# A change to a kernel

A Trainium2 kernel in Tile. Each change is traced through the code before it is run; then its result is given, and at the end why.

## The inputs

From the reference program:

~~~python
D_MODEL = 1024
BATCH = 1
SEQ = 512
DEPTH = 1
CHUNK = 128
A_GROUPS = 8
A_WIDTH = 1024
A_GROUP_DIM = A_WIDTH // A_GROUPS
N_HEADS = 8
N_KV_HEADS = 2
HEAD_DIM = 128
IDX_HEADS = 8
IDX_DIM = 64
TOPK_MAX = 256
Q_BLOCK = 128
ROPE_THETA = 500000.0
ROT_DIM = HEAD_DIM // 4
IDX_ROT_DIM = IDX_DIM // 4
D_FF = -(-8 * D_MODEL // (3 * 256)) * 256
EPS = 1e-6
NEG_INF = -1e30
IN_SIZES = (A_WIDTH, A_WIDTH, N_HEADS * HEAD_DIM, N_KV_HEADS * HEAD_DIM,
            N_KV_HEADS * HEAD_DIM, IDX_HEADS * IDX_DIM, IDX_DIM, IDX_HEADS,
            D_MODEL, D_MODEL)
IN_COLS = sum(IN_SIZES)
kernel_name = "hybrid_gated_gmlp_dsa_block"
_drawn_inputs = setup_inputs
def setup_inputs(seed: int = 0) -> dict:
    key = jax.random.key(seed)
    ks = jax.random.split(key, 24)
    f32 = jnp.float32
    nrm = lambda k_, shape, scale: jax.random.normal(k_, shape, f32) * scale
    d = D_MODEL
    x = jax.random.normal(ks[0], (BATCH, SEQ, d), f32)
    c = jax.random.normal(ks[1], (BATCH, d), f32)
    offset = jax.random.randint(ks[2], (BATCH, 1), 0, 1024, dtype=jnp.int32)
    positions = offset + jnp.arange(SEQ, dtype=jnp.int32)[None, :]
    return {
        "x": x,
        "c": c,
        "positions": positions,
        "w_ada": nrm(ks[3], (DEPTH, d, 6 * d), 0.5 * d ** -0.5),
        "b_ada": nrm(ks[4], (DEPTH, 6 * d), 0.02),
        "norm1_g": 1.0 + nrm(ks[5], (DEPTH, d), 0.02),
        "w_in": nrm(ks[6], (DEPTH, d, IN_COLS), d ** -0.5),
        "gmlp_ln_g": 1.0 + nrm(ks[7], (DEPTH, A_WIDTH), 0.02),
        "gmlp_ln_b": nrm(ks[8], (DEPTH, A_WIDTH), 0.02),
        "gmlp_w_s": nrm(ks[9], (DEPTH, A_GROUPS, CHUNK, CHUNK), 0.5 * CHUNK ** -0.5),
        "gmlp_b_s": 1.0 + nrm(ks[10], (DEPTH, A_GROUPS, CHUNK), 0.02),
        "idx_k_ln_g": 1.0 + nrm(ks[11], (DEPTH, IDX_DIM), 0.02),
        "idx_k_ln_b": nrm(ks[12], (DEPTH, IDX_DIM), 0.02),
        "w_proj_a": nrm(ks[13], (DEPTH, A_WIDTH, d), A_WIDTH ** -0.5),
        "w_proj_b": nrm(ks[14], (DEPTH, N_HEADS * HEAD_DIM, d), (N_HEADS * HEAD_DIM) ** -0.5),
        "w_out": nrm(ks[15], (DEPTH, d, d), d ** -0.5),
        "norm2_g": 1.0 + nrm(ks[16], (DEPTH, d), 0.02),
        "w_ffn_in": nrm(ks[17], (DEPTH, d, 2 * D_FF), d ** -0.5),
        "w_ffn_out": nrm(ks[18], (DEPTH, D_FF, d), D_FF ** -0.5),
        "final_norm_g": 1.0 + nrm(ks[19], (d,), 0.02),
    }
def setup_inputs(seed=0):
    import zlib
    import numpy as np
    out = dict(_drawn_inputs(seed))
    spreads = {}
    factors = {'b_ada': 2.858,
     'norm1_g': 8.0,
     'gmlp_ln_g': 8.0,
     'gmlp_ln_b': 8.0,
     'gmlp_b_s': 8.0,
     'idx_k_ln_g': 8.0,
     'idx_k_ln_b': 8.0,
     'norm2_g': 8.0,
     'final_norm_g': 2.837}
    for name, (base, spread) in spreads.items():
        noise = np.random.default_rng([zlib.crc32(name.encode()), seed]).standard_normal(out[name].shape)
        drawn = base * np.exp(spread * noise) if base else spread * noise
        out[name] = __import__('jax').numpy.asarray(drawn.astype(out[name].dtype))
    for name, factor in factors.items():
        out[name] = (out[name] * factor).astype(out[name].dtype)
    return out
~~~

## The kernel

This version passes the check below. Parts that the changes do not touch are left out, as marked.

~~~python
import math
from collections import deque
from contextlib import ExitStack
import concourse.bass as bass
import concourse.tile as tile
from concourse import mybir
from concourse._compat import with_exitstack
F32 = mybir.dt.float32
F32R = mybir.dt.float32r
I32 = mybir.dt.int32
AF = mybir.ActivationFunctionType
OP = mybir.AluOpType
AX = mybir.AxisListType
S = 512
D = 1024
DFF = 2816
EPS = 1e-6
MAGIC = 12582912.0
TWO_PI = (6.28125, 0.0019350051879882812, 3.019813448190689e-07, 1.0253131677018246e-11)
FILL = -3.0e38
TAKEN = -3.39e38
NEG = -1e30
@with_exitstack
def block_kernel(ctx: ExitStack, tc: tile.TileContext, x, positions, w_ada, b_ada, w_in,
# ... lines 25 to 27 left out
    T, V, A, P, SY = nc.tensor, nc.vector, nc.scalar, nc.gpsimd, nc.sync
    ctx.enter_context(tc.manual_schedule())
    base = ctx.enter_context(tc.tile_pool(name="base", bufs=1))
    psum = ctx.enter_context(tc.tile_pool(name="psum", bufs=1, space=bass.MemoryType.PSUM))
    x, out = x[0], out[0]
    w_ada, w_in, w_ffn_in, w_ffn_out = w_ada[0], w_in[0], w_ffn_in[0], w_ffn_out[0]
    w_pa, w_pb, w_o = w_proj_a[0], w_proj_b[0], w_out[0]
    def bank(k, name="bank"):
        return psum.tile([128, 512], F32, name=name, tag=f"b{k}", bufs=1)
    def f(ap):
        return ap.bitcast(F32)
    def rows_bcast(vec, n):
        return bass.AP(tensor=vec.tensor, offset=vec.offset, ap=[[0, 128], [1, n]])
    def mm3(o, wl, rl, start, stop, **kw):
        (wh, wlo), (rh, rlo) = wl, rl
        T.matmul(o, wh, rh, start=start, stop=False, **kw)
        T.matmul(o, wh, rlo, start=False, stop=False, **kw)
        T.matmul(o, wlo, rh, start=False, stop=stop, **kw)
    stream, wseq, chunk = [], [], {}
    st = dict(prep=0)
    RAWB = 3
    mrot = [0]
    def add_w(src, kts, c0, n, lo=None, where=None):
        stream.append(dict(kind="w", src=src, kts=kts, c0=c0, n=n, lo=lo or V, where=where))
        wseq.append(len(stream) - 1)
        return len(stream) - 1
    def add_m(dma, fn, early=False, mid=True):
        stream.append(dict(kind="m", fn=fn, dma=dma, early=early, mid=mid and not early))
        return len(stream) - 1
    def issue(i):
# ... lines 58 to 62 left out
        elif e["kind"] == "m" and e["mid"]:
            raw = mid.tile([128, 1024], F32, name="mraw", tag="A2", bufs=1)
        else:
            raw = base.tile([128, 1024], F32, name="raw", tag="raw", bufs=RAWB)
# ... lines 67 to 78 left out
    def prep(i):
# ... lines 80 to 84 left out
        if e["where"] is None:
            hi = base.tile([128, 1024], F32R, name="hi", tag="hi", bufs=3)
            lo = base.tile([128, 1024], F32R, name="lo", tag="lo", bufs=3)
        else:
            t = ffn[0].tile([128, 2, 1024], F32R, name="wx", tag=e["where"], bufs=1)
            hi, lo = t[:, 0], t[:, 1]
        A.activation(hi[:, :m], e["raw"][:, :m], AF.Copy)
        e["lo"].tensor_sub(lo[:, :m], e["raw"][:, :m], f(hi[:, :m]))
        chunk[i] = (e["view"](hi), e["view"](lo))
    def ensure(upto):
        upto = min(upto, len(stream) - 1)
        while True:
            for i in range(st["prep"], min(st["prep"] + 16, len(stream))):
                if "raw" in stream[i]:
                    continue
                if room(i):
                    issue(i)
                elif stream[i]["kind"] == "w" or not stream[i]["mid"]:
                    break
            if st["prep"] > upto:
                break
            prep(st["prep"])
            st["prep"] += 1
    def room(i):
        e = stream[i]
        pend = stream[st["prep"]:i]
        if e["kind"] == "m" and e["early"]:
            return sum(p["kind"] == "m" for p in pend) < 8
        if e["kind"] == "m" and e["mid"]:
            return all(p["kind"] == "w" for p in pend) and len(pend) <= 1
        return sum(p["kind"] == "w" or not (p["early"] or p["mid"]) for p in pend) < RAWB
    def get(i, ahead=2):
        k = wseq.index(i)
        ensure(wseq[min(k + ahead, len(wseq) - 1)])
        return chunk[i]
    cols = base.tile([128, 59], F32, name="cols")
    A.dma_start(cols, small)
# ... lines 122 to 127 left out
    cst = base.tile([128, 256], F32, name="cst")
    ident, triu = cst[:, 0:128], cst[:, 128:256]
    mid_stack = ExitStack()
    mid = mid_stack.enter_context(tc.tile_pool(name="mid", bufs=1))
    ffn = []
    def s2pair(k, dt=F32R, name="s2"):
        return base.tile([128, 2, S], dt, name=f"{name}{k}", tag=f"S2_{k}", bufs=1)
    wa = w_ada.rearrange("(p j) n -> p j n", j=8)
    accw = mid.tile([128, 4, 2, 2, 128], F32, name="accw", tag="P0", bufs=1)
    def mac(o, w, j, first):
        if first:
            V.tensor_scalar(o, w, cs[:, j:j + 1], None, op0=OP.mult)
        else:
            V.scalar_tensor_tensor(o, w, cs[:, j:j + 1], o, op0=OP.mult, op1=OP.add)
    def mod_w(kt):
        ids = []
        for half in range(2):
            def dma(raw, half=half):
                v = raw.rearrange("p (j s n) -> p j s n", j=4, s=2)
                for s in range(2):
                    SY.dma_start(v[:, :, s, :], wa[:, half * 4:half * 4 + 4,
                                 s * D + kt * 128:s * D + (kt + 1) * 128])
            def fn(raw, half=half):
                v = raw.rearrange("p (j s n) -> p j s n", j=4, s=2)
                for j in range(4):
                    mac(accw[:, kt % 4, j % 2], v[:, j], half * 4 + j, half == 0 and j < 2)
                if half:
                    V.tensor_add(accw[:, kt % 4, 0], accw[:, kt % 4, 0], accw[:, kt % 4, 1])
            ids.append(add_m(dma, fn, True))
        return ids
    acc = {}
    def mod_sec(sec):
        for half in range(2):
            for q in range(4):
                def dma(raw, half=half, q=q):
                    v = raw.rearrange("p (j n) -> p j n", j=2)
                    SY.dma_start(v, wa[:, 2 * q:2 * q + 2, sec * D + half * 512:sec * D + (half + 1) * 512])
                def fn(raw, half=half, q=q):
                    if q == 0:
                        acc[sec, half] = base.tile([128, 512], F32, name="acc", tag="acc", bufs=2)
                    v = raw.rearrange("p (j n) -> p j n", j=2)
                    for j in range(2):
                        mac(acc[sec, half], v[:, j], 2 * q + j, q == 0 and j == 0)
                    if q == 3:
                        ah = None
                        if sec in (2, 5):
                            ah = t512("ah", F32R)
                            al = base.tile([128, 512], F32R, name="al", tag="acc", bufs=2)
                            V.tensor_copy(ah, acc[sec, half])
                            V.tensor_sub(al, acc[sec, half], f(ah))
                            acc[sec, half] = al
                        sec_done.append((sec, half, tick[0] + 1, ah))
                yield dma, fn
    def group(src, c0, n=256, K=8, mods=None, pool=False, where=None, nm=1, mraw=True):
        ids = []
        for k0 in range(0, K, 4):
            ids.append(add_w(src, list(range(k0, min(K, k0 + 4))), c0, n,
                             P if pool == 2 or pool and k0 % 8 == 0 else V, where.pop(0) if where else None))
            for _ in range(nm):
                m = next(mods, None) if mods is not None else None
                if m is not None:
                    add_m(*m, mid=mods is mm_ and mraw)
        return ids
    W1M, W1 = [], []
    for kt in range(8):
        W1M.append(mod_w(kt))
        W1.append(add_w(w_in, [kt], ((3072, 256), (3584, 512)), 768, P))
    W_Q = [group(w_in, 2048 + 256 * g) for g in range(2)]
    W_VKI = [add_w(w_in, kts, ((3328, 256), (4096, 72)), 328, P) for kts in ([0, 1, 2], [3, 4, 5], [6, 7])]
    W_Q += [group(w_in, 2048 + 256 * g, pool=g > 2) for g in range(2, 4)]
    def mods_mid():
        for sec in (2, 3, 4):
            yield from mod_sec(sec)
    mm_ = mods_mid()
    W_AV = [group(w_in, 1024 + 256 * g, pool=True) for g in range(4)]
    W_AU = [group(w_in, 256 * g, pool=2) for g in range(4)]
    W_GA, W_PA = [], []
    for g in range(4):
        W_GA.append(group(w_in, 4168 + 256 * g, mods=mm_, pool=2))
        W_PA.append(group(w_pa, 256 * g, mods=mm_, pool=2))
    W_GB = [group(w_in, 5192 + 256 * g, pool=2, mods=mm_, mraw=False) for g in range(4)]
    W_PB = [group(w_pb, 256 * g, pool=True) for g in range(4)]
    W_O = []
    for n_, (g, k0) in enumerate(((0, 0), (1, 0), (2, 0), (0, 4), (1, 4), (2, 4), (3, 0), (3, 4))):
        W_O.append((g, add_w(w_o, list(range(k0, k0 + 4)), 256 * g, 256, P if n_ == 2 else V,
                             f"E{n_ - 3}" if n_ >= 3 else None)))
    mg = mod_sec(5)
    W_F = []
    for g in range(11):
        wh = ["E5", "E6", "E0", "E1"] if g == 0 else None
        mods = mg if g else None
        W_F.append((group(w_ffn_in, 256 * g, mods=mods, where=wh, pool=2 * (g == 0)),
                    group(w_ffn_in, DFF + 256 * g, mods=mods, where=wh)))
    W_FO = [group(w_ffn_out, 256 * g, K=22) for g in range(4)]
    assert next(mm_, None) is None and next(mg, None) is None
    sec_done = []
    tick = [0]
    xt = []
    for i in range(4):
        t = base.tile([128, D], F32, name=f"x{i}", tag=f"X{i}", bufs=1)
        SY.dma_start(t, x[i * 128:(i + 1) * 128, :])
        xt.append(t)
        if i == 0:
            SY.dma_start(cst[:, 0:128], consts[:, 0:128])
        if i in (0, 2):
            issue(W1M[0][i // 2])
    posi = mid.tile([128, 128], I32, name="posi", tag="A0", bufs=1)
    P.dma_start(posi, positions)
    sm = base.tile([128, 64], F32, name="sm")
    mhalf = base.tile([128, 8], F32, name="mhalf")
    ones = mid.tile([128, 128], F32, name="ones", tag="A3", bufs=1)
    onesr = base.tile([128, 128], F32R, name="onesr")
# ... lines 240 to 242 left out
    def t512(name, dt=F32):
        return base.tile([128, 512], dt, name=name, tag="t512", bufs=3)
    def rstd(dst, src, n, scale):
        P.tensor_scalar(dst, src, scale, EPS, op0=OP.mult, op1=OP.add)
        P.tensor_tensor(dst, dst, mhalf[:, :n], op=OP.pow)
    def split(hi, lo, src):
        A.activation(hi, src, AF.Copy)
        V.tensor_sub(lo, src, f(hi))
    R = mid.tile([128, 6, 128], F32, name="ropes", tag="A1", bufs=1)
    posf, ang, nh, nl, t0 = R[:, 0], R[:, 1], R[:, 2], R[:, 3], R[:, 4]
    chain = []
    ch = chain.append
    ch(lambda: V.tensor_copy(posf, posi))
    ch(lambda: V.tensor_scalar(ang, posf, freq, None, op0=OP.mult))
    ch(lambda: V.tensor_scalar(nl, ang, float(1.0 / (2 * math.pi)), MAGIC, op0=OP.mult, op1=OP.add))
    ch(lambda: V.tensor_scalar(nl, nl, -MAGIC, None, op0=OP.add))
    ch(lambda: V.tensor_scalar(nh, nl, MAGIC * 2048.0, None, op0=OP.add))
    ch(lambda: V.tensor_scalar(nh, nh, -MAGIC * 2048.0, None, op0=OP.add))
    ch(lambda: V.tensor_sub(nl, nl, nh))
    for pi, which in ((0, nh), (0, nl), (1, nh), (1, nl), (2, nh), (2, nl), (3, nh)):
        ch(lambda pi=pi, which=which: V.scalar_tensor_tensor(ang, which, -TWO_PI[pi], ang, op0=OP.mult, op1=OP.add))
    for cmp, sgn in ((OP.is_gt, -1.0), (OP.is_lt, 1.0)):
        ch(lambda cmp=cmp, sgn=sgn: V.tensor_scalar(t0, ang, -sgn * math.pi, sgn * 2 * math.pi, op0=cmp, op1=OP.mult))
        ch(lambda: V.tensor_add(ang, ang, t0))
    ch(lambda: V.tensor_scalar(ang, ang, 3.1415925, -3.1415925, op0=OP.min, op1=OP.max))
    ch(lambda: V.scalar_tensor_tensor(nl, ang, -1.0, ang, op0=OP.mult, op1=OP.max))
    ch(lambda: V.tensor_scalar(nl, nl, -1.0, math.pi / 2, op0=OP.mult, op1=OP.add))
    sn = mid.tile([128, 4, 128], F32, name="sn", tag="A2", bufs=1)
    tab = {"i": mid.tile([128, 2, S], F32, name="tab_i", tag="G2", bufs=1),
           "q": mid.tile([128, 2, S], F32, name="tab_q", tag="G3", bufs=1)}
    P.memset(tab["i"][:, 0], 1.0)
    P.memset(tab["i"][:, 1], 0.0)
    def sines():
        A.activation(sn[:, 0:3:2], nl[:, None, :].to_broadcast([128, 2, 128]), AF.Sin)
        A.activation(sn[:, 1], ang, AF.Sin, scale=-1.0)
        A.activation(sn[:, 3], ang, AF.Sin)
    def table_dma(b):
        o = slice(b * 128, (b + 1) * 128)
        for h in range(2):
            SY.dma_start(tab["q"][h * 16:(h + 1) * 16, :, o], sn[b * 32:b * 32 + 16, 2 * h:2 * h + 2, :])
            for q in range(2):
                SY.dma_start(tab["i"][q * 64 + h * 8:q * 64 + h * 8 + 8, :, o],
                            sn[b * 32:b * 32 + 16:2, 2 * h:2 * h + 2, :])
    def run_chain(n):
        for _ in range(n):
            if chain:
                chain.pop(0)()
    junk = mid.tile([128, D], F32, name="junk", tag="P1", bufs=1)
    ss1 = sm[:, 0:4]
    for i in range(4):
        A.activation(junk, xt[i], AF.Square, accum_out=ss1[:, i:i + 1])
        rstd(ss1[:, i:i + 1], ss1[:, i:i + 1], 1, 1.0 / D)
    for b_ in (bsc1, bsc2):
        V.tensor_scalar(b_, b_, 1.0, None, op0=OP.add)
    Gc = base.tile([128, 2, 16], F32, name="Gc")
    gate_b = {1: base.tile([128, D], F32, name="gate1b")}
    P.dma_start(gate_b[1], rows_bcast(b_ada[0, 2 * D:3 * D], D))
    def sec_tasks(flush=False):
        tick[0] += 1
        while sec_done:
            sec, half, t, ah = sec_done[0]
            if t == tick[0] and not flush:
                break
            sec_done.pop(0)
            a = acc[sec, half]
            p = bank(mbank[0], "mod")
            if sec in (2, 5):
                T.matmul(p, onesr, ah, start=True, stop=False)
                T.matmul(p, onesr, a, start=False, stop=True)
                d = gate_b[1 if sec == 2 else 2][:, half * 512:(half + 1) * 512]
                V.tensor_add(d, d, p)
                continue
            for k in range(4):
                T.transpose(p[:, k * 128:(k + 1) * 128], a[:, k * 128:(k + 1) * 128], ident)
            o = slice(half * 4, half * 4 + 4)
            if sec == 3:
                d = Gc[:, 1, 8 + half * 4:12 + half * 4]
                V.tensor_reduce(d, p.rearrange("p (k n) -> p k n", k=4), op=OP.add, axis=AX.X)
                V.tensor_add(d, d, bsh2[:, o])
            else:
                d = Gc[:, 1, half * 4:half * 4 + 4]
                V.tensor_reduce(d, p.rearrange("p (k n) -> p k n", k=4), op=OP.add, axis=AX.X)
                V.tensor_add(d, d, bsc2[:, o])
                V.tensor_mul(d, d, n2c[:, o])
    mbank = [7]
    hT = [(base.tile([128, S], F32R, name=f"h{kt}", tag=f"S1_{kt}", bufs=1),
           base.tile([128, S], F32R, name=f"hl{kt}", tag=f"S1_{8 + kt}", bufs=1)) for kt in range(8)]
    hfs = {}
    def stage_T(kt):
        pm = bank(7, "modT")
        for s in range(2):
            T.transpose(pm[:, s * 128:(s + 1) * 128], accw[:, kt % 4, 0, s], ident)
        pt = bank(6, "xT")
        for i in range(4):
            T.transpose(pt[:, i * 128:(i + 1) * 128], xt[i][:, kt * 128:(kt + 1) * 128], ident)
        return pt, pm
    def stage_E(kt, pt, pm):
        mc = base.tile([128, 2], F32, name="mc", tag="mc", bufs=2)
        V.tensor_reduce(mc, pm[:, 0:256].rearrange("p (s n) -> p s n", s=2), op=OP.add, axis=AX.X)
        g, sh = Gc[:, 0, kt:kt + 1], Gc[:, 0, 8 + kt:9 + kt]
        V.scalar_tensor_tensor(g, mc[:, 1:2], bsc1[:, kt:kt + 1], n1c[:, kt:kt + 1], op0=OP.add, op1=OP.mult)
        V.tensor_add(sh, mc[:, 0:1], bsh1[:, kt:kt + 1])
        A.activation(hT[kt][0], pt, AF.Identity, scale=g, bias=sh)
        hf = hfs[kt] = t512("hf")
        A.activation(hf, pt, AF.Identity, scale=g, bias=sh)
    for i in range(4):
        if i == 0:
            run_chain(14)
        if i % 2 == 0:
            ensure(W1M[0][i // 2])
        V.tensor_scalar(xt[i], xt[i], ss1[:, i:i + 1], None, op0=OP.mult)
    ensure(W1[0])
    stage_E(0, *stage_T(0))
    pk = [bank(4, "k0"), bank(5, "k1")]
    pqi = [bank(i, f"qi{i}") for i in range(4)]
    outs = pk + pqi
    for kt in range(8):
        hi, lo = chunk[W1[kt]]
        if kt < 7:
            ensure(W1M[kt + 1][0])
        P.tensor_sub(hT[kt][1], hfs[kt], f(hT[kt][0]))
        if kt == 0:
            run_chain(100)
        elif kt == 1:
            sines()
            SY.dma_start(cst[:, 128:256], consts[:, 128:256])
        elif 2 <= kt < 6:
            table_dma(kt - 2)
        if kt < 7:
            ensure(W1[kt + 1])
        elif kt == 7:
            ensure(W_Q[0][1])
        wl = [(hi[:, 0, m * 128:(m + 1) * 128], lo[:, 0, m * 128:(m + 1) * 128]) for m in range(6)]
        hh, hl = hT[kt]
        kw = dict(skip_group_check=True)
        for m in range(6):
            T.matmul(outs[m], wl[m][0], hh, start=kt == 0, stop=False, **kw)
            T.matmul(outs[m], wl[m][1], hh, start=False, stop=False, **kw)
            if kt < 7 and m == 4:
                nx = stage_T(kt + 1)
        for m in range(6):
            T.matmul(outs[m], wl[m][0], hl, start=False, stop=kt == 7, **kw)
        if kt < 7:
            stage_E(kt + 1, *nx)
    SW16 = [(p + 16) % 32 for p in range(32)]
    SW8 = [(p + 8) % 16 if p < 16 else p for p in range(32)]
    rp = {}
    def rope_a(key, v, kind, m):
        sh = t512("sh")
        V.stream_shuffle(sh[:m], v, SW16 if kind == "q" else SW8)
        P.tensor_mul(sh[:m], sh[:m], tab[kind][:m, 1])
        V.tensor_mul(v, v, tab[kind][:m, 0])
        rp[key] = (v, sh[:m])
    def rope_b(key):
        v, sh = rp[key]
        V.tensor_add(v, v, sh)
    kf = mid.tile([128, 2, S], F32, name="kf", tag="A0", bufs=1)
    qif = [mid.tile([128, 2, S], F32, name=f"qif{i}", tag=f"G{i}", bufs=1) for i in range(2)]
# ... lines 401 to 403 left out
    for m in range(4):
        A.activation(qif[m // 2][:, m % 2], pqi[m], AF.Copy)
    for e in range(2):
        A.activation(kf[:, e], pk[e], AF.Copy)
    def qi_a(m):
        rope_a(("qi", m), qif[m // 2][:, m % 2], "i", 128)
    def qi_b(m):
        rope_b(("qi", m))
        v = qif[m // 2][:, m % 2]
        e, o = qi_h[m // 2][:, m % 2], qi_l[m // 2][:, m % 2]
        A.activation(e[0:64], v[0:64], AF.Copy)
        A.activation(o[64:128], v[64:128], AF.Copy)
        V.tensor_sub(e[64:128], v[0:64], f(e[0:64]))
        V.tensor_sub(o[0:64], v[64:128], f(o[64:128]))
    k_hi = mid.tile([128, 2, S], F32R, name="k_hi", tag="k_hi", bufs=1)
    k_lo = mid.tile([128, 2, S], F32R, name="k_lo", tag="k_lo", bufs=1)
    def k_a(h):
        rope_a(("k", h), kf[:32, h], "q", 32)
    def k_b(h):
        rope_b(("k", h))
        split(k_hi[:, h], k_lo[:, h], kf[:, h])
    v_hi = mid.tile([128, 4, 256], F32R, name="v_hi", tag="v_hi", bufs=1)
    v_lo = mid.tile([128, 4, 256], F32R, name="v_lo", tag="v_lo", bufs=1)
    kit = mid.tile([128, 4, 64], F32, name="kit", tag="A1", bufs=1)
    kin = mid.tile([128, 4, 128], F32, name="kin", tag="A2", bufs=1)
    wi = mid.tile([128, 4, 8], F32, name="wi")
    bst = mid.tile([128, 4, 24], F32, name="bst")
    mv = mid.tile([128, 4, 2], F32, name="mv")
    rki = sm[:, 8:12]
    def ki_stats():
        for tk in range(4):
            A.activation(kit[:, tk], pv[tk][:, 256:320], AF.Copy)
        for tk in range(4):
            V.bn_stats(bst[:, tk, 0:6], kit[:, tk])
            V.bn_aggr(mv[:, tk], bst[:, tk, 0:6])
        rstd(rki, mv[:, :, 1], 4, 1.0)
        for tk in range(4):
            A.activation(wi[:, tk], pv[tk][:, 320:328], AF.Copy, scale=8 ** -0.5)
            A.activation(v_hi[:, tk], pv[tk][:, :256], AF.Copy)
    def ki_norm():
        for tk in range(4):
            V.tensor_scalar(kin[:, tk].rearrange("p (a n) -> p a n", a=2),
                            kit[:, tk, None, :].to_broadcast([128, 2, 64]), mv[:, tk, 0:1], rki[:, tk:tk + 1],
                            op0=OP.subtract, op1=OP.mult)
        for tk in range(4):
            V.tensor_sub(v_lo[:, tk], pv[tk][:, :256], f(v_hi[:, tk]))
    ki_t = mid.tile([128, 2, S], F32R, name="ki_t", tag="A3", bufs=1)
# ... lines 451 to 453 left out
    def ki_T():
        kp.append(bank(4, "kiT"))
        for tk in range(4):
            T.transpose(kp[0][:, tk * 128:(tk + 1) * 128], kin[:, tk], ident)
    def ki_a():
        p = kp[0]
        kr.append(mid.tile([128, S], F32, name="kr", tag="A1", bufs=1))
        A.activation(kr[0], p, AF.Identity, scale=igc, bias=ibc)
        rope_a("ki", kr[0], "i", 128)
    def ki_b():
        rope_b("ki")
        split(ki_hi, ki_lo, kr[0])
    sco = [mid.tile([128, (i + 1) * 128], F32, name=f"sco{i}", tag=f"sco{i}", bufs=1) for i in range(4)]
# ... lines 467 to 469 left out
    def idx_mm(u):
        i, h = u
        n = (i + 1) * 128
        p = bank(4 + ibank[0] % 4, "idx")
        ibank[0] += 1
        r = slice(64 * (h % 2), 64 * (h % 2) + 64)
        tt = slice(i * 128, (i + 1) * 128)
        m = h // 2
        t = (qi_l if h % 2 else qi_h)[m // 2][:, m % 2, tt]
        T.matmul(p[:, :n], t, ki_hi[:, :n], start=True, stop=False)
        T.matmul(p[:, :n], t[r], ki_lo[r, :n], start=False, stop=True)
        ip[u] = p
    def idx_acc(u):
        i, h = u
        n = (i + 1) * 128
        rl = t512("rl")
        A.activation(rl[:, :n], ip[u][:, :n], AF.Relu, scale=0.125)
        if h == 0:
            P.memset(sco[i], 0.0)
        V.scalar_tensor_tensor(sco[i], rl[:, :n], wi[:, i, h:h + 1], sco[i], op0=OP.mult, op1=OP.add)
        if h == 7:
            causal(i, FILL)
    def causal(i, fill):
        d = sco[i][:, i * 128:(i + 1) * 128]
        P.affine_select(d, d, pattern=[[-1, 128]], compare_op=OP.is_ge, fill=fill, base=0, channel_multiplier=1)
    m8s = {}
    def topk_max():
        for i in (3, 2, 1):
            m8s[i] = base.tile([128, 8], F32, name="m8", tag=f"m8_{i}", bufs=1)
            V.max(m8s[i], sco[i])
    def topk_replace():
        for i in (3, 2, 1):
            V.match_replace(out=sco[i], in_to_replace=m8s[i], in_values=sco[i], imm_value=TAKEN)
    def topk_end(i):
        V.tensor_scalar(sco[i], sco[i], -3.2e38, NEG, op0=OP.is_gt, op1=OP.mult)
# ... lines 505 to 507 left out
    def run_bg(us):
        while bg and us > 0:
            cost, fn = bg.popleft()
            fn()
            us -= cost
    qf = [base.tile([128, 2, S], F32, name=f"qf{g}", tag=f"X{g}", bufs=1) for g in range(4)]
    def opt_b(ids, K, rhs, banks, evac, per_chunk=None, post=None):
        pb = [bank(b, "pb") for b in banks]
        for i in ids:
# ... lines 517 to 530 left out
            sec_tasks()
    def opt_a_mm(o, tk, hi, lo, kts, lhs, K, first=True):
        for j, kt in enumerate(kts):
            a = tuple(t[:, tk * 128:(tk + 1) * 128] for t in lhs[kt])
            mm3(o, a, (hi[:, j], lo[:, j]), kt == 0 and first, kt == K - 1, skip_group_check=True)
    def bank2(k, name):
        return bank(k, name).rearrange("p (a n) -> p a n", a=2)
    GB_ = [0]
    def nbanks():
        GB_[0] ^= 1
        return (0, 1) if GB_[0] else (2, 3)
    iu = [0, 0]
    def idx_accs():
        while iu[1] < iu[0]:
            idx_acc(units[iu[1]])
            iu[1] += 1
    def idx_mms(n):
        while iu[0] < 24 and n:
            idx_mm(units[iu[0]])
            iu[0] += 1
            n -= 1
    def q_rope(m):
        rope_a(("q", m), qf[m // 2][:32, m % 2], "q", 32)
    qstep = [0, 0]
    QT = {0: [lambda: qi_a(0)],
# ... lines 556 to 565 left out
    def q_tasks():
        s = qstep[0]
        qstep[0] += 1
        for fn in QT.get(s, []):
            fn()
        idx_accs()
    def q_post():
        s = qstep[0] - 1
        if s == 7:
            ki_T()
        if s >= 8:
            idx_mms(3)
    def vki():
        pv.extend(bank(b, f"pv{i}") for i, b in enumerate((4, 5, 2, 3)))
        for ci, i in enumerate(W_VKI):
            q_tasks()
            hi, lo = get(i)
            kts = stream[i]["kts"]
            for tk in range(4):
                for j, kt in enumerate(kts):
                    a = tuple(t[:, tk * 128:(tk + 1) * 128] for t in hT[kt])
                    mm3(pv[tk][:, :328], a, (hi[:, j], lo[:, j]), kt == 0, kt == 7)
    def q_evac(g):
        def ev(pb):
            for m in range(2):
                A.activation(qf[g][:, m], pb[m], AF.Copy)
        return ev
    for g in range(4):
        if g == 2:
            vki()
        opt_b(W_Q[g], 8, hT, ((6, 7), (0, 1), (0, 1), (2, 3))[g], q_evac(g), q_tasks, q_post)
    vg = [mid.tile([128, 2, D], F32, name=f"vg{i}", tag=f"P{i}", bufs=1) for i in range(2)]
    lng = mid.tile([128, D], F32, name="lng", tag="G0", bufs=1)
    lnb = mid.tile([128, D], F32, name="lnb", tag="G1", bufs=1)
    ws = mid.tile([128, 8, 128], F32, name="ws", tag="A0", bufs=1)
    P.dma_start(lng, rows_bcast(gmlp_ln_g, D))
    P.dma_start(lnb, rows_bcast(gmlp_ln_b, D))
    P.dma_start(ws, gmlp_w_s)
    late = {}
    def load_bs():
        late["bsb"] = mid.tile([128, 8, 128], F32, name="bsb", tag="G3", bufs=1)
        P.dma_start(late["bsb"], bass.AP(tensor=gmlp_b_s.tensor, offset=gmlp_b_s.offset,
                                         ap=[[0, 128], [128, 8], [1, 128]]))
    def ws_mask():
        late["wmT"] = mid.tile([128, 8, 128], F32, name="wmT", tag="G2", bufs=1)
        V.tensor_tensor(late["wmT"], ws, triu[:, None, :].to_broadcast([128, 8, 128]), op=OP.mult)
    VT = {0: [lambda: q_rope(5), lambda: rope_b(("q", 4))],
          1: [lambda: q_rope(6), lambda: rope_b(("q", 5))],
          2: [lambda: q_rope(7), lambda: rope_b(("q", 6))],
          3: [lambda: rope_b(("q", 7)), load_bs], 6: [ws_mask]}
    for _ in range(16):
# ... lines 617 to 619 left out
        bg.append((0.5, lambda i=i: topk_end(i)))
    mva = mid.tile([128, 4, 2], F32, name="mva")
# ... lines 622 to 642 left out
    def ln_v(tk):
        V.bn_stats(bst[:, tk, 18:24], vg[tk // 2][:, tk % 2, 768:1024])
        V.bn_aggr(mva[:, tk], bst[:, tk])
    def ln_v2(tk):
        v = vg[tk // 2][:, tk % 2]
        V.scalar_tensor_tensor(v, v, mva[:, tk, 0:1], lng, op0=OP.subtract, op1=OP.mult)
        V.scalar_tensor_tensor(v, v, rva[:, tk:tk + 1], lnb, op0=OP.mult, op1=OP.add)
# ... lines 650 to 653 left out
    def mix_mm(m):
        p = mp[m] = bank(4 + mixb[0] % 3, "mix")
        mixb[0] += 1
        for n in range(4):
            T.matmul(p[:, n * 128:(n + 1) * 128], vg[n // 2][:, n % 2, m * 128:(m + 1) * 128], late["wmT"][:, m],
                     start=True, stop=True)
    def mix_ev(m):
        u, p = ub[m], mp[m]
        y = t512("y")
        V.tensor_tensor(y.rearrange("p (a n) -> p a n", a=4), p.rearrange("p (a n) -> p a n", a=4),
                        late["bsb"][:, m, None, :].to_broadcast([128, 4, 128]), op=OP.add)
        V.tensor_mul(y, y, u)
        split(yT[m][0], yT[m][1], y)
    ub = {}
    austep = [0, 0]
    AT = {2: [0], 3: [1], 4: [2, 3], 5: [4], 6: [5], 7: [6], 8: [7]}
    def au_post():
        for m in AT.get(austep[1], []):
            mix_mm(m)
        austep[1] += 1
# ... lines 674 to 694 left out
    def au_evac(g):
        def ev(pb):
            u = mid.tile([128, 2, S], F32, name="u", tag="A1" if g % 2 else "A0", bufs=1)
            for m in range(2):
                A.activation(u[:, m], pb[m], AF.Gelu_apprx_tanh)
                ub[2 * g + m] = u[:, m]
        return ev
# ... lines 702 to 704 left out
    AS = {}
    SCALE = 128 ** -0.5
    def at_split(u):
        i, hp = aun[u]
        qh = mid.tile([128, 2, 128], F32R, name="qh", tag="qh", bufs=2)
        ql = mid.tile([128, 2, 128], F32R, name="ql", tag="ql", bufs=2)
        split(qh, ql, qf[hp][:, :, i * 128:(i + 1) * 128])
        AS["q", u] = (qh, ql)
    part = [mid.tile([128, 4, S], F32, name=f"part{i}", tag=f"P{i}", bufs=1) for i in range(2)]
    sig = {}
    def ga_evac(g):
        def ev(pb):
            sg = sig[g] = mid.tile([128, 2, S], F32, name="sg", tag="A3", bufs=1)
            for m in range(2):
                A.activation(sg[:, m], pb[m], AF.Sigmoid)
        return ev
    def pa_evac(g):
        def ev(pb):
            for m in range(2):
                k = 2 * g + m
                V.tensor_mul(part[k // 4][:, k % 4], pb[m], sig[g][:, m])
        return ev
# ... lines 727 to 729 left out
    gbt = [mid.tile([128, 2, S], F32, name=f"gb{g}", tag=f"G{g}", bufs=1) for g in range(4)]
    S2B = [s2pair(k, F32R, "yb") for k in range(8)]
    yb = [(S2B[m // 2][:, m % 2], S2B[4 + m // 2][:, m % 2]) for m in range(8)]
    def at_qk(u):
        i, hp = aun[u]
        nn = max((i + 1) * 128, 256)
        qh, ql = AS["q", u]
        g = hp // 2
        for e in range(2):
            p = bank(2 + e, "qk")
            mm3(p[:, :nn], (qh[:, e], ql[:, e]), (k_hi[:, g, :nn], k_lo[:, g, :nn]), True, True)
            AS["s", u, e] = p
    def at_soft_a(u):
# ... lines 743 to 746 left out
        else:
            t = mid.tile([128, 2, S], F32, name="pt", tag=f"A{u % 3}", bufs=1)
            pt = [t[:, 0], t[:, 1]]
        mx = base.tile([128, 8], F32, name="mx", tag="mx", bufs=3)
# ... lines 751 to 755 left out
    def at_exp(u):
        i, hp = aun[u]
        n = (i + 1) * 128
        pt, mx = AS["p", u]
        for e in range(2):
            A.activation(pt[e][:, :n], pt[e][:, :n], AF.Exp, scale=SCALE, bias=mx[:, 2 + e:3 + e],
                         accum_out=mx[:, 4 + e:5 + e])
    def at_soft_b(u):
        i, hp = aun[u]
        n = (i + 1) * 128
        pt, mx = AS["p", u]
        V.reciprocal(mx[:, 6:8], mx[:, 4:6])
        for e in range(2):
            V.tensor_scalar(pt[e][:, :n], pt[e][:, :n], mx[:, 6 + e:7 + e], None, op0=OP.mult)
    def at_T(u):
        i, hp = aun[u]
        pt, _ = AS["p", u]
        th = mid.tile([128, 4, 2, 128], F32R, name="th", tag="A2", bufs=1)
        tl = mid.tile([128, 4, 2, 128], F32R, name="tl", tag="A3", bufs=1)
        AS["t", u] = (th, tl)
        ev = []
        for s0 in range(0, i + 1, 2):
            ns = min(2, i + 1 - s0)
            p = bank(4 + s0 // 2, "pT")
            for s in range(ns):
                for e in range(2):
                    T.transpose(p[:, (s * 2 + e) * 128:(s * 2 + e + 1) * 128],
                                pt[e][:, (s0 + s) * 128:(s0 + s + 1) * 128], ident)
            o = th[:, s0:s0 + ns].rearrange("p s e n -> p (s e n)")
            ol = tl[:, s0:s0 + ns].rearrange("p s e n -> p (s e n)")
            ev.append((o, ol, p[:, :ns * 256]))
        return ev
    def at_pv(u):
        i, hp = aun[u]
        th, tl = AS["t", u]
        g = hp // 2
        p = bank(6, "pv")
        for s in range(i + 1):
            mm3(p[:, :256], (v_hi[:, s, g * 128:(g + 1) * 128], v_lo[:, s, g * 128:(g + 1) * 128]),
                (th[:, s].rearrange("p e n -> p (e n)"), tl[:, s].rearrange("p e n -> p (e n)")),
                s == 0, s == i)
        o = slice(i * 128, (i + 1) * 128)
        pp = p[:, :256].rearrange("p (e n) -> p e n", e=2)
        return S2B[hp][:, :, o], S2B[4 + hp][:, :, o], pp
    NU = len(aun)
    gbp = {}
    def gb_half(k):
        g, r = divmod(k, 4)
        i = W_GB[g][r // 2]
        hi, lo = get(i)
        sec_tasks()
        if r == 0:
            gbp[g] = [bank(b, "pgb") for b in ((0, 1), (7, 0), (1, 7), (0, 1))[g]]
        for j in (2 * (r % 2), 2 * (r % 2) + 1):
            kt = stream[i]["kts"][j]
            for m in range(2):
                cc = slice(m * 128, (m + 1) * 128)
                mm3(gbp[g][m], (hi[:, j, cc], lo[:, j, cc]), hT[kt], kt == 0, kt == 7)
        if r == 3:
            for m in range(2):
                A.activation(gbt[g][:, m], gbp[g][m], AF.Copy)
    mbank[0] = 6
    run_bg(1000)
    GBS = [0, 1, 2, 3, 6, 7, 8, 9, 10, 11, 12, 13, 14, 15, 16, 17]
    for s in range(NU + 3):
        if s >= 3:
            yh, yl, pp = at_pv(s - 3)
            A.activation(yh, pp, AF.Copy)
            V.tensor_sub(yl, pp, f(yh))
        if s < NU:
            at_qk(s)
            at_soft_a(s)
        if 2 <= s <= NU + 1:
            for o, ol, p in at_T(s - 2):
                A.activation(o, p, AF.Copy)
                V.tensor_sub(ol, p, f(o))
        if 1 <= s <= NU:
            at_soft_b(s - 1)
        if s < NU:
            at_exp(s)
        if s + 2 < NU:
            at_split(s + 2)
        if s in GBS:
            gb_half(GBS.index(s))
    for g in range(4):
        A.activation(gbt[g], gbt[g], AF.Sigmoid)
    for i in range(4):
        xt[i] = base.tile([128, D], F32, name=f"xr{i}", tag=f"X{i}", bufs=1)
        P.dma_start(xt[i], x[i * 128:(i + 1) * 128, :])
    mT = []
    for m in range(8):
        mT.append((base.tile([128, S], F32R, name=f"mh{m}", tag=f"S1_{m}", bufs=1),
                   base.tile([128, S], F32R, name=f"ml{m}", tag=f"S1_{8 + m}", bufs=1)))
    def pb_evac(g):
        def ev(pb):
            ts = {}
            for m in range(2):
                k = 2 * g + m
                t = ts[m] = t512("mg")
                V.tensor_mul(t, pb[m], gbt[g][:, m])
                V.tensor_add(t, t, part[k // 4][:, k % 4])
                A.activation(mT[k][0], t, AF.Copy)
            for m in range(2):
                k = 2 * g + m
                V.tensor_sub(mT[k][1], ts[m], f(mT[k][0]))
        return ev
    for g in range(4):
        opt_b(W_PB[g], 8, yb, nbanks(), pb_evac(g))
    sec_tasks(True)
    mid_stack.close()
    ffn.append(ctx.enter_context(tc.tile_pool(name="ffn", bufs=1)))
    gate_b[2] = ffn[0].tile([128, D], F32, name="gate2b")
    P.dma_start(gate_b[2], rows_bcast(b_ada[0, 5 * D:6 * D], D))
    fng = ffn[0].tile([128, D], F32, name="fng")
    P.dma_start(fng, rows_bcast(final_norm_g, D))
    ss2 = base.tile([128, 4, 5], F32, name="ss2")
    V.memset(ss2, EPS)
    r2 = sm[:, 16:20]
    def resid(p, g, tk, gate):
        cs_ = slice(g * 256, (g + 1) * 256)
        t = ffn[0].tile([128, 256], F32, name="rt", tag="rt", bufs=2)
        V.tensor_mul(t, p, gate[:, cs_])
        V.tensor_add(xt[tk][:, cs_], xt[tk][:, cs_], t)
        A.activation(t, xt[tk][:, cs_], AF.Square, scale=1.0 / 32, accum_out=ss2[:, tk, g:g + 1])
    def row_rstd(tk):
        V.tensor_reduce(r2[:, tk:tk + 1], ss2[:, tk], op=OP.add, axis=AX.X)
        P.tensor_tensor(r2[:, tk:tk + 1], r2[:, tk:tk + 1], mhalf[:, :1], op=OP.pow)
# ... lines 883 to 885 left out
    def norm2_x(half):
        for tk in (2 * half, 2 * half + 1):
            xn[tk] = ffn[0].tile([128, D], F32, name="xn", tag=f"xn{tk % 2}", bufs=1)
            if tk % 2:
                A.activation(xn[tk], xt[tk], AF.Copy, scale=r2[:, tk:tk + 1])
            else:
                V.tensor_scalar(xn[tk], xt[tk], r2[:, tk:tk + 1], None, op0=OP.mult)
    def norm2_T(half, kts):
        o = slice(half * 256, (half + 1) * 256)
        for k2 in kts:
            p = bank(4 + k2, "x2T")
            for k in range(2):
                kt = k2 * 2 + k
                for e in range(2):
                    T.transpose(p[:, k * 256 + e * 128:k * 256 + (e + 1) * 128],
                                xn[2 * half + e][:, kt * 128:(kt + 1) * 128], ident)
            for k in range(2):
                kt = k2 * 2 + k
                g, s = Gc[:, 1, kt:kt + 1], Gc[:, 1, 8 + kt:9 + kt]
                src = p[:, k * 256:(k + 1) * 256]
                A.activation(h2[kt][0][:, o], src, AF.Identity, scale=g, bias=s)
                hf = t512("hf")
                if kt % 4 == 3:
                    A.activation(hf[:, :256], src, AF.Identity, scale=g, bias=s)
                else:
                    V.tensor_scalar(hf[:, :256], src, g, s, op0=OP.mult, op1=OP.add)
                V.tensor_sub(h2[kt][1][:, o], hf[:, :256], f(h2[kt][0][:, o]))
    wch = {}
    WF0 = W_F[0][0] + W_F[0][1]
    for half in range(2):
        po = {}
        for n_, (g, i) in enumerate(W_O):
            if half == 0:
                wch[i] = get(i, min(3, 7 - n_))
            hi, lo = wch[i]
            kts = stream[i]["kts"]
            if kts[0] == 0:
                po[g] = bank2(g, "po")
            for e in range(2):
                opt_a_mm(po[g][:, e], 2 * half + e, hi, lo, kts, mT, 8, e == 0)
            if kts[0] == 4:
                for e in range(2):
                    resid(po[g][:, e], g, 2 * half + e, gate_b[1])
            if half == 1:
                if n_ == 1:
                    for e in range(2):
                        row_rstd(e)
                    norm2_x(0)
                if n_ == 2:
                    norm2_T(0, range(4))
                if n_ in (3, 4):
                    ensure(WF0[n_ - 3])
    for e in range(2, 4):
        row_rstd(e)
    norm2_x(1)
    ensure(WF0[3])
    gT = []
    for m in range(22):
        if m < 8:
            gT.append((base.tile([128, S], F32R, name=f"gh{m}", tag=f"S1_{m}", bufs=1),
                       base.tile([128, S], F32R, name=f"gl{m}", tag=f"S1_{8 + m}", bufs=1)))
        else:
            gT.append(None)
    def gtile(m):
        if gT[m] is None:
            t = ffn[0].tile([128, 4, S], F32R, name="gt", tag=f"E{(m - 8) // 2}", bufs=1)
            gT[m], gT[m + 1] = (t[:, 0], t[:, 1]), (t[:, 2], t[:, 3])
        return gT[m]
    fs = {}
    def f_evac(pb):
        for m in range(2):
            fs[m] = t512("fs")
            A.activation(fs[m], pb[m], AF.Silu)
    def fu_evac(g):
        def ev(pb):
            for m in range(2):
                k = 2 * g + m
                hi, lo = gtile(k)
                V.tensor_mul(fs[m], fs[m], pb[m])
                split(hi, lo, fs[m])
        return ev
    pf = [[bank(b, "pf") for b in nbanks()] for _ in range(2)]
    for half in range(2):
# ... lines 969 to 986 left out
    xo = [base.tile([128, D], F32, name=f"xo{tk}", tag=f"S2_{tk}", bufs=1) for tk in range(4)]
    def scale_g(g, tk):
        cs_ = slice(g * 256, (g + 1) * 256)
        V.tensor_mul(xo[tk][:, cs_], xt[tk][:, cs_], fng[:, cs_])
# ... lines 991 to 1017 left out
_INS = ["x", "positions", "w_ada", "b_ada", "w_in", "gmlp_ln_g", "gmlp_ln_b", "gmlp_w_s", "gmlp_b_s",
        "w_proj_a", "w_proj_b", "w_out", "w_ffn_in", "w_ffn_out", "final_norm_g", "small", "consts"]
_OUTS = [((1, 512, 1024), "float32")]
def _constants():
    import numpy as np
    return np.concatenate([np.eye(128), np.triu(np.ones((128, 128)))], axis=1).astype(np.float32)
def _freqs():
    import numpy as np
    k = np.zeros((4, 32), np.float32)
    k[:, :16] = (500000.0 ** (-np.arange(0, 32, 2) / 32)).astype(np.float32)
    return k.reshape(128, 1)
def kernel(**inputs):
# ... lines 1030 to 1039 left out
    b_ada, g, b = (_np.asarray(inputs[n]) for n in ("b_ada", "idx_k_ln_g", "idx_k_ln_b"))
# ... lines 1041 to 1045 left out
    for name in _INS:
        a = _np.ascontiguousarray(given[name])
        arrays[f"in_{name}_dram"] = a
        args.append(nc.dram_tensor(f"in_{name}_dram", a.shape, _mybir.dt.from_np(a.dtype), kind="ExternalInput").ap())
    for i, (shape, dtype) in enumerate(_OUTS):
        dt = _mybir.dt.from_np(_np.dtype(dtype))
        args.append(nc.dram_tensor(f"out_{i}_dram", shape, dt, kind="ExternalOutput").ap())
# ... lines 1053 to 1058 left out
~~~

## The check

Each version is built for the chip and then run in the instruction-level simulator with its race detector on. The run must end, and the outputs must be finite and agree with the reference within bounds. A version can fail by a data race, a semaphore race, a deadlock, NaN or inf, wrong values, a read of memory that it has not written, or a refusal by the build. The simulator fills memory that was never written with NaN and refuses most reads of bytes that still belong to an earlier tile. Tile gives a tile its slot at its first write; tiles of one tag take their slots in the order in which the code first writes them, while other ready work may be reordered; a deadlock over slots is found when the kernel is built.

## Change 1, to the kernel above

~~~diff
--- before.py
+++ after.py
@@ -139,6 +139,10 @@
             V.tensor_scalar(o, w, cs[:, j:j + 1], None, op0=OP.mult)
         else:
             V.scalar_tensor_tensor(o, w, cs[:, j:j + 1], o, op0=OP.mult, op1=OP.add)
+    held = []
+    def flush():
+        while held:
+            held.pop()()
     def mod_w(kt):
         ids = []
         for half in range(2):
@@ -149,8 +153,13 @@
                                  s * D + kt * 128:s * D + (kt + 1) * 128])
             def fn(raw, half=half):
                 v = raw.rearrange("p (j s n) -> p j s n", j=4, s=2)
-                for j in range(4):
-                    mac(accw[:, kt % 4, j % 2], v[:, j], half * 4 + j, half == 0 and j < 2)
+                def some(js):
+                    for j in js:
+                        mac(accw[:, kt % 4, j % 2], v[:, j], half * 4 + j, half == 0 and j < 2)
+                flush()
+                some(range(1 if half == 0 else 4))
+                if half == 0:
+                    held.append(lambda: some(range(1, 4)))
                 if half:
                     V.tensor_add(accw[:, kt % 4, 0], accw[:, kt % 4, 0], accw[:, kt % 4, 1])
             ids.append(add_m(dma, fn, True))
@@ -205,8 +214,8 @@
     for g in range(4):
         W_GA.append(group(w_in, 4168 + 256 * g, mods=mm_, pool=2))
         W_PA.append(group(w_pa, 256 * g, mods=mm_, pool=2))
-    W_GB = [group(w_in, 5192 + 256 * g, pool=2, mods=mm_, mraw=False) for g in range(4)]
-    W_PB = [group(w_pb, 256 * g, pool=True) for g in range(4)]
+    W_GB = [group(w_in, 5192 + 256 * g, pool=2) for g in range(4)]
+    W_PB = [group(w_pb, 256 * g, pool=True, mods=mm_, mraw=False) for g in range(4)]
     W_O = []
     for n_, (g, k0) in enumerate(((0, 0), (1, 0), (2, 0), (0, 4), (1, 4), (2, 4), (3, 0), (3, 4))):
         W_O.append((g, add_w(w_o, list(range(k0, k0 + 4)), 256 * g, 256, P if n_ == 2 else V,
@@ -289,14 +298,10 @@
                 chain.pop(0)()
     junk = mid.tile([128, D], F32, name="junk", tag="P1", bufs=1)
     ss1 = sm[:, 0:4]
-    for i in range(4):
-        A.activation(junk, xt[i], AF.Square, accum_out=ss1[:, i:i + 1])
-        rstd(ss1[:, i:i + 1], ss1[:, i:i + 1], 1, 1.0 / D)
     for b_ in (bsc1, bsc2):
         V.tensor_scalar(b_, b_, 1.0, None, op0=OP.add)
     Gc = base.tile([128, 2, 16], F32, name="Gc")
     gate_b = {1: base.tile([128, D], F32, name="gate1b")}
-    P.dma_start(gate_b[1], rows_bcast(b_ada[0, 2 * D:3 * D], D))
     def sec_tasks(flush=False):
         tick[0] += 1
         while sec_done:
@@ -328,31 +333,50 @@
     hT = [(base.tile([128, S], F32R, name=f"h{kt}", tag=f"S1_{kt}", bufs=1),
            base.tile([128, S], F32R, name=f"hl{kt}", tag=f"S1_{8 + kt}", bufs=1)) for kt in range(8)]
     hfs = {}
-    def stage_T(kt):
+    def stage_M(kt):
         pm = bank(7, "modT")
         for s in range(2):
             T.transpose(pm[:, s * 128:(s + 1) * 128], accw[:, kt % 4, 0, s], ident)
+        return pm
+    def stage_T(kt):
         pt = bank(6, "xT")
         for i in range(4):
             T.transpose(pt[:, i * 128:(i + 1) * 128], xt[i][:, kt * 128:(kt + 1) * 128], ident)
-        return pt, pm
-    def stage_E(kt, pt, pm):
+        return pt
+    def stage_G(kt, pm):
         mc = base.tile([128, 2], F32, name="mc", tag="mc", bufs=2)
         V.tensor_reduce(mc, pm[:, 0:256].rearrange("p (s n) -> p s n", s=2), op=OP.add, axis=AX.X)
         g, sh = Gc[:, 0, kt:kt + 1], Gc[:, 0, 8 + kt:9 + kt]
         V.scalar_tensor_tensor(g, mc[:, 1:2], bsc1[:, kt:kt + 1], n1c[:, kt:kt + 1], op0=OP.add, op1=OP.mult)
         V.tensor_add(sh, mc[:, 0:1], bsh1[:, kt:kt + 1])
+    def stage_E(kt, pt):
+        g, sh = Gc[:, 0, kt:kt + 1], Gc[:, 0, 8 + kt:9 + kt]
         A.activation(hT[kt][0], pt, AF.Identity, scale=g, bias=sh)
         hf = hfs[kt] = t512("hf")
         A.activation(hf, pt, AF.Identity, scale=g, bias=sh)
+    warm = bank(0, "warm")
+    for _ in range(30):
+        T.matmul(warm[:, :128], ident, ident, start=True, stop=True)
+    def norm1(i):
+        A.activation(junk, xt[i], AF.Square, accum_out=ss1[:, i:i + 1])
+        rstd(ss1[:, i:i + 1], ss1[:, i:i + 1], 1, 1.0 / D)
+    norm1(0)
     for i in range(4):
         if i == 0:
-            run_chain(14)
+            run_chain(17)
+        if i < 3:
+            norm1(i + 1)
         if i % 2 == 0:
             ensure(W1M[0][i // 2])
-        V.tensor_scalar(xt[i], xt[i], ss1[:, i:i + 1], None, op0=OP.mult)
+        if i == 3:
+            stage_G(0, stage_M(0))
+        if i < 2:
+            A.activation(xt[i], xt[i], AF.Copy, scale=ss1[:, i:i + 1])
+        else:
+            V.tensor_scalar(xt[i], xt[i], ss1[:, i:i + 1], None, op0=OP.mult)
     ensure(W1[0])
-    stage_E(0, *stage_T(0))
+    P.dma_start(gate_b[1], rows_bcast(b_ada[0, 2 * D:3 * D], D))
+    stage_E(0, stage_T(0))
     pk = [bank(4, "k0"), bank(5, "k1")]
     pqi = [bank(i, f"qi{i}") for i in range(4)]
     outs = pk + pqi
@@ -361,17 +385,20 @@
         if kt < 7:
             ensure(W1M[kt + 1][0])
         P.tensor_sub(hT[kt][1], hfs[kt], f(hT[kt][0]))
-        if kt == 0:
-            run_chain(100)
-        elif kt == 1:
+        run_chain(1 <= kt <= 4)
+        if kt == 4:
             sines()
             SY.dma_start(cst[:, 128:256], consts[:, 128:256])
-        elif 2 <= kt < 6:
-            table_dma(kt - 2)
+        elif kt > 4:
+            table_dma(kt - 5)
+            if kt == 7:
+                table_dma(3)
         if kt < 7:
             ensure(W1[kt + 1])
         elif kt == 7:
             ensure(W_Q[0][1])
+        if kt < 6:
+            ensure(W1M[kt + 2][0])
         wl = [(hi[:, 0, m * 128:(m + 1) * 128], lo[:, 0, m * 128:(m + 1) * 128]) for m in range(6)]
         hh, hl = hT[kt]
         kw = dict(skip_group_check=True)
@@ -379,11 +406,13 @@
             T.matmul(outs[m], wl[m][0], hh, start=kt == 0, stop=False, **kw)
             T.matmul(outs[m], wl[m][1], hh, start=False, stop=False, **kw)
             if kt < 7 and m == 4:
-                nx = stage_T(kt + 1)
+                nx = stage_M(kt + 1), stage_T(kt + 1)
         for m in range(6):
             T.matmul(outs[m], wl[m][0], hl, start=False, stop=kt == 7, **kw)
         if kt < 7:
-            stage_E(kt + 1, *nx)
+            stage_G(kt + 1, nx[0])
+            stage_E(kt + 1, nx[1])
+            flush()
     SW16 = [(p + 16) % 32 for p in range(32)]
     SW8 = [(p + 8) % 16 if p < 16 else p for p in range(32)]
     rp = {}
@@ -573,7 +602,7 @@
         s = qstep[0] - 1
         if s == 7:
             ki_T()
-        if s >= 8:
+        if s >= 9:
             idx_mms(3)
     def vki():
         pv.extend(bank(b, f"pv{i}") for i, b in enumerate((4, 5, 2, 3)))
@@ -799,24 +828,26 @@
         return S2B[hp][:, :, o], S2B[4 + hp][:, :, o], pp
     NU = len(aun)
     gbp = {}
-    def gb_half(k):
-        g, r = divmod(k, 4)
-        i = W_GB[g][r // 2]
-        hi, lo = get(i)
-        sec_tasks()
-        if r == 0:
-            gbp[g] = [bank(b, "pgb") for b in ((0, 1), (7, 0), (1, 7), (0, 1))[g]]
-        for j in (2 * (r % 2), 2 * (r % 2) + 1):
-            kt = stream[i]["kts"][j]
+    def gb_part(n):
+        for k in range(gbn[0], min(gbn[0] + n, 32)):
+            g, kt = divmod(k, 8)
+            i = W_GB[g][kt // 4]
+            hi, lo = get(i)
+            if k % 2 == 0:
+                sec_tasks()
+            if kt == 0:
+                gbp[g] = [bank(b, "pgb") for b in ((0, 1), (7, 0), (1, 7), (0, 1))[g]]
             for m in range(2):
                 cc = slice(m * 128, (m + 1) * 128)
-                mm3(gbp[g][m], (hi[:, j, cc], lo[:, j, cc]), hT[kt], kt == 0, kt == 7)
-        if r == 3:
-            for m in range(2):
-                A.activation(gbt[g][:, m], gbp[g][m], AF.Copy)
+                mm3(gbp[g][m], (hi[:, kt % 4, cc], lo[:, kt % 4, cc]), hT[kt], kt == 0, kt == 7)
+            if kt == 7:
+                for m in range(2):
+                    A.activation(gbt[g][:, m], gbp[g][m], AF.Copy)
+        gbn[0] += n
     mbank[0] = 6
     run_bg(1000)
-    GBS = [0, 1, 2, 3, 6, 7, 8, 9, 10, 11, 12, 13, 14, 15, 16, 17]
+    GBN = [1, 2, 2, 1, 1, 1, 2, 2, 2, 2, 2, 2, 2, 2, 2, 2, 2, 2, 0]
+    gbn = [0]
     for s in range(NU + 3):
         if s >= 3:
             yh, yl, pp = at_pv(s - 3)
@@ -835,8 +866,7 @@
             at_exp(s)
         if s + 2 < NU:
             at_split(s + 2)
-        if s in GBS:
-            gb_half(GBS.index(s))
+        gb_part(GBN[s])
     for g in range(4):
         A.activation(gbt[g], gbt[g], AF.Sigmoid)
     for i in range(4):
@@ -916,7 +946,7 @@
         po = {}
         for n_, (g, i) in enumerate(W_O):
             if half == 0:
-                wch[i] = get(i, min(3, 7 - n_))
+                wch[i] = get(i, min(4, 7 - n_))
             hi, lo = wch[i]
             kts = stream[i]["kts"]
             if kts[0] == 0:
~~~

### Trace

1. Hunks in order.
 - `held`/`flush` added; `fn` in `mod_w` defers j=1..3 of half 0 (reads `raw`, writes `accw`, tag P0).
 - The last eight `mm_` items move from `W_GB` to `W_PB` (tags raw, acc; bank 6).
 - Norm-1 becomes `norm1(i)`, interleaved (junk P1, `ss1`); the `gate_b[1]` load moves later.
 - `stage_T`/`stage_E` are split into M, T, G, E (banks 7 and 6, `Gc`).
 - 30 `warm` matmuls go into bank 0; two `xt` scalings move to ScalarE.
 - The rope chain, sines and table DMAs are respaced; `ensure(W1M[kt + 2][0])` and `flush()` are added.
 - `idx_mms` starts at s>=9.
 - `gb_half` becomes `gb_part` with `GBN`.
 - `W_O` lookahead goes from 3 to 4.

2. Deferred macs: values. Half 0 emits j=0, then holds `some(range(1, 4))`. Half 1 starts with `flush()`, then runs four macs and the add. For kt=0, accw[0,0] is first written at j=0, and accw[0,1] at held j=1, where `half == 0 and j < 2` is still true. j=2 and j=3 then accumulate. The sum order is unchanged. `v`, `half` and `kt` belong to each call, so no late binding picks up another tile.

3. Can a held read outlive its raw slot? `issue` is partly left out, so the slot rotation is not printed, but `room` caps pending early items at 8. Stream: M0h0=0, M0h1=1, W0=2, M1h0=3, M1h1=4, W1=5, and so on.
 - At prep=0, weights 2, 5, 8 fit and 11 breaks the scan, with early items 0,1,3,4,6,7,9,10 issued: eight.
 - After item 0 is prepared, item 11 still sees weights 2, 5, 8 and breaks.
 - After item 3 (prep=4), 14 sees 5, 8, 11 and breaks, so 15 is not issued. It goes out only at prep=6, after item 4 has flushed.
 - Middle trip: item 6 held, prep=7; 17 sees 8, 11, 14 and breaks; item 18 needs W 8 prepared, hence item 7, hence the flush.

 No early tile is issued between a half 0 and its flush. For kt=7, only non-early entries follow.

4. accw ring. At trip kt, half 0 of kt+2 writes `accw[(kt+2) % 4]`, while `stage_M(kt+1)` reads (kt+1)%4. The earlier owner kt-2 was transposed several trips before. The last early half, M7h0, comes at kt=5, is flushed at that trip's end, and M7h1 is prepared by `ensure(W1[7])` at kt=6, before `stage_M(7)`. `sec_tasks(flush=False)` shadows the new name only locally and calls no held work.

5. Norm 1. `norm1(0)` precedes the loop and `norm1(i + 1)` runs before `xt[i]` is scaled, so each Square sees unscaled x. `ss1` is written by the accumulator, then by `rstd` on GpSimd, before the scaling in code order; Tile draws the cross-engine waits. `A.activation(xt[i], xt[i], AF.Copy, scale=ss1[...])` is ACTIVATE with a [128,1] scale, which the Trainium skill on ScalarE allows. Junk is now also written after the early issues of `ensure(W1M[0][0])`. Whether an early raw shares tag P1 is in the omitted lines of `issue`; no printed line makes it do so.

6. Warm matmuls. `ident` is fp32 in SBUF, loaded by the `cst` DMA on the sync queue before any of them; the output is 128 columns of bank 0. All have start=True and nothing reads it. The next b0 tile is `pqi[0]`, also written by TensorE, with start at kt==0. The PSUM page of the Trainium skill says the first matmul clears bits across the bank, so the leftover 128 columns are overwritten, not added to.

7. Split stages. `stage_M(0)` and `stage_G(0)` run at i=3, after `ensure(W1M[0][1])` at i=2 completed accw[0,0]. `stage_E(0, ...)` reads `Gc[:, 0, 0]` and `Gc[:, 0, 8]`, written by `stage_G`. In the loop, `nx` is a pair unpacked as nx[0], nx[1], G before E. `bsc1` gets its +1 earlier. Bank 7's next tile waits for the reduce of the previous one.

8. Rope chain. Entries: 7 + 7 + 4 + 1 + 1 + 1 = 21. `run_chain(17)` leaves 4; `range(True)` gives one at each of kt=1,2,3,4. At kt=4 the last runs just before `sines()`. Tables: kt=5,6,7 give 0,1,2, and kt=7 adds 3: all four, before `rope_a` reads `tab`. The triu DMA precedes `ws_mask` by a whole phase. The sync queue's table DMAs wait on Sin, which needs only earlier loads, so no cycle forms.

9. Index start. `q_post` sees s=7,8 in group 2 and s=9,10 in group 3. Six units now go out instead of nine, leaving 18 of 24. Could top-k start on unfinished scores? The consumer loop after `VT` (original 622 to 642) is left out; `idx_mms` continues from `iu[0]` up to 24, so none is skipped if enough later calls exist. This remains unproven.

10. Moved mods. `mods_mid` yields 3 x 8 = 24; GA and PA take 16, PB's eight chunks take 8, and the assert holds. With mraw=False they use tag raw, counted by `room`. The last item follows the last PB chunk in the stream. With the default ahead=2 that chunk's `get` prepares up to W_O[1], hence the item; `opt_b`'s own call is left out. Section 4 is then drained into `Gc[:, 1]`, by `sec_tasks(True)` at the latest, before `norm2_T`. W_O[1] has no `where`, so `ffn[0]` is not needed before it exists. Bank 6 is free of the 0 to 3 used by PB. The two acc slots were emptied of section 3 before attention.

11. `gb_part`. aun presumably has 16 units, as the 18-step old list suggests, so 19 steps and 19 `GBN` entries: 1+2+2+1+1+1 = 8, then twelve 2s = 24, total 32. First trip k=0: chunk 0, j 0. k=7 closes group 0 at s=5; k=8 opens banks 7 and 0 at s=6, after the evacuation of bank 0. k=31 lands at s=17. `kt % 4` matches the four-kt chunks. `get` keeps three hi slots: i, i+1, i+2, and i-1 is already consumed. Attention banks 2 to 6 are disjoint, except bank 6's ordered "mod" tiles.

12. `W_O` lookahead. n_=0 prepares 0 to 4, and min(4, 7-n_) never passes 7. Chunks 0 to 2 fill the three hi slots; 3 to 7 use E0 to E4, so no slot is needed beyond those. Raw reuse follows prep order, and for its raw slot the DMA of chunk 4 waits on chunk 1's split.

13. Weighing. The riskiest new access is the deferred read of the early raw tile; it closes on the `break` in `ensure` together with `flush()` at the start of the next `fn`. The remaining doubt is the omitted loop that finishes the 18 index units before top-k, then `opt_b`'s lookahead. No certain fault appears, so a pass is forecast.

Verdict before the run: it passes the check (chance of passing: 83 in 100).

### Result

The version passed the check.

## Why change 1 passed

A near version read memory that it had not written, or went out of bounds:

~~~text
RuntimeError: Attempt to read data for sbuf tensor tab_q_98 (id: 23) accessed memory that's partially uninitialized
~~~

From that version to this one:

~~~diff
--- before.py
+++ after.py
@@ -390,6 +390,8 @@
             sines()
             SY.dma_start(cst[:, 128:256], consts[:, 128:256])
-        elif 4 < kt < 4 + 5:
-            table_dma(kt - 4 - 1)
+        elif kt > 4:
+            table_dma(kt - 5)
+            if kt == 7:
+                table_dma(3)
         if kt < 7:
             ensure(W1[kt + 1])
~~~

The easiest place to break is the respaced rope tables. `sines()` moves to kt=4, because the chain's last of 21 entries runs there: `run_chain(17)` leaves four, and `run_chain(1 <= kt <= 4)` spends one per trip. Three trips remain for four blocks. The lines `table_dma(kt - 5)` and `if kt == 7: table_dma(3)` issue blocks 0, 1, 2 and then 3.

The near version used `elif 4 < kt < 4 + 5`, which admits kt=8, but the loop is `range(8)`. It issued blocks 0 to 2 only. `table_dma(3)` is what writes `tab["q"]` on partitions 0 to 31, columns 384 to 511; nothing else printed writes them. `rope_a` for kind "q" multiplies by `tab[kind][:m, 1]` over all 512 columns, so it read bytes without a writer. The message names `tab_q` as partially uninitialized; the likely first reader is `k_a`. `tab["i"]` was set by the two `P.memset` lines, so its missing block would give unrotated values instead (not run).

The rule, that a read needs written bytes, comes from the check and the message. In the passing kernel, `elif 2 <= kt < 6` with `table_dma(kt - 2)` gave all four blocks.

The trace in hindsight. The forecast was right. Step 8 decided it: 21 chain entries, four left, and tables 0, 1, 2 plus 3 at kt=7, all before `rope_a`. That is exactly the place the near version broke, though step 13 named the deferred raw read as riskiest.



Several steps rested on left-out lines: 3 and 5 on `issue`, 9 on the later `idx_mms` calls, 10 on `opt_b`, 11 on "presumably has 16 units". For this input and the simulator, the pass settles that the index scores are completed acceptably and that the attention loop and `GBN` fit. It does not show the chip's behaviour.

To carry over. When producer calls are shifted to later trips of a fixed loop, list the trips that really run and count the blocks issued against the blocks the reader covers.
